# A change to a kernel

A Trainium2 kernel in raw Bass. Each change is traced through the code before it is run; then its result is given, and at the end why.

## The inputs

From the reference program:

~~~python
D_MODEL = 1024
BATCH = 1
SEQ = 512
DEPTH = 2
GRID_W = 64
CTX_LEN = 256
N_MIXERS = 2
N_ATTN_LAYERS = (DEPTH + N_MIXERS - 1) // N_MIXERS
N_RET_LAYERS = DEPTH // N_MIXERS
HEAD_DIM = 64
N_HEADS = D_MODEL // HEAD_DIM
N_KV_HEADS = N_HEADS // 4
GQA_GROUP = N_HEADS // N_KV_HEADS
WINDOW = 128
ATTN_BLOCK = 128
ATTN_PROJ = (N_HEADS + 2 * N_KV_HEADS) * HEAD_DIM
RET_HEADS = D_MODEL // 256
RET_QK_DIM = D_MODEL // RET_HEADS
RET_V_DIM = 2 * D_MODEL // RET_HEADS
RET_VWIDTH = 2 * D_MODEL
RET_CHUNK = 128
RET_PROJ = 2 * D_MODEL + 2 * RET_VWIDTH
D_FF = -(-8 * D_MODEL // (3 * 256)) * 256
ROPE_BASE = 10000.0
EPS = 1e-6
NEG_INF = -1e30
HY_WIDTH = D_MODEL // 4
HY_GROUPS = 4
ATT_WIDTH = D_MODEL // 2
ATT_HEADS = 4
ATT_HEAD_DIM = ATT_WIDTH // (2 * ATT_HEADS)
POOL_WINDOWS = (2, 4, 8, 16)
POOL_WIDTH = D_MODEL - HY_WIDTH - ATT_WIDTH
POOL_GROUP = POOL_WIDTH // len(POOL_WINDOWS)
IN_WIDTH = 3 * HY_WIDTH + 3 * ATT_WIDTH + POOL_WIDTH
ROPE_THETA = 500000.0
def setup_inputs(seed=0):
    out = dict(first_inputs(seed))
    for name, value in second_inputs(seed + 1).items():
        if name != "x":
            out[name + "_2"] = value
    return out
def setup_inputs(seed=0):
    import zlib
    import numpy as np
    out = dict(_drawn_inputs(seed))
    spreads = {}
    factors = {'norm1_g': 4.291,
     'norm2_g': 4.164,
     'attn_q_norm': 8.0,
     'attn_k_norm': 8.0,
     'attn_sink': 8.0,
     'ret_gn_g': 6.874,
     'hy_conv_b_2': 3.981,
     'hy_fb1_2': 5.807,
     'hy_freq1_2': 5.002,
     'hy_fb2_2': 4.341,
     'hy_freq2_2': 5.056,
     'att_lq1_2': 8.0,
     'att_lk1_2': 4.78,
     'att_lk2_2': 9.41,
     'att_subln_g_2': 3.531,
     'pool_b_2': 7.455,
     'pool_scale_2': 3.926,
     'moe_bgc_2': 5.582,
     'moe_bgf_2': 28.236,
     'ple_bg_2': 27.55,
     'att_lq2_2': 3.278}
    for name, (base, spread) in spreads.items():
        noise = np.random.default_rng([zlib.crc32(name.encode()), seed]).standard_normal(out[name].shape)
        drawn = base * np.exp(spread * noise) if base else spread * noise
        out[name] = jnp.asarray(drawn.astype(out[name].dtype))
    for name, factor in factors.items():
        out[name] = (out[name] * factor).astype(out[name].dtype)
    return out
~~~

## The kernel

This version passes the check below. Parts that the changes do not touch are left out, as marked.

~~~python
import itertools
import math
from contextlib import ExitStack
import numpy as np
import concourse.bass as bass
from concourse import mybir
from concourse.alu_op_type import AluOpType as ALU
F32 = mybir.dt.float32
F32R = mybir.dt.float32r
ACT = mybir.ActivationFunctionType
AX = mybir.AxisListType
P = 128
D = 1024
S = 512
L = 256
T_ALL = S + L
# ... lines 17 to 32 left out
NB = 13056
NR = 18432
# ... lines 35 to 64 left out
    def then_inc(self, sem, by):
        return self
NOTHING = Nothing()
class Engine:
    def __init__(self, e):
        self.e, self.met, self.at = e, {}, ()
    def wait_ge(self, sem, value):
        if self.met.get(sem.name, 0) < value:
            self.met[sem.name] = value
            if self.e is not None:
                self.e.wait_ge(sem, value)
    def matmul(self, o, w, x, first, last):
        return NOTHING if self.e is None else self.e.matmul(o, w, x, start=first, stop=last)
    def transpose(self, o, x, ident):
        return NOTHING if self.e is None else self.e.transpose(o, x, ident)
    def activation(self, *a, **k):
        return NOTHING if self.e is None else self.e.activation(*a, **k)
    def tensor_copy(self, *a):
        return NOTHING if self.e is None else self.e.tensor_copy(*a)
    def tensor_tensor(self, *a):
        return NOTHING if self.e is None else self.e.tensor_tensor(*a)
# ... lines 86 to 116 left out
    def value_load(self, x, low, high):
        return 0 if self.e is None else self.e.value_load(x, min_val=low, max_val=high)
# ... lines 119 to 123 left out
    def done(self, *events, by=1):
        self.n += by
        for event in events:
            self.table[event] = self.n
        return self.sem, by
    def mark(self, event):
        self.table[event] = self.n
    def at(self, event):
        return self.sem, self.value(event)
    def value(self, event):
        return self.table[event] if self.sure else self.table.get(event, 0)
    def now(self):
        return self.sem, self.n
class Ring:
    def __init__(self, aps):
        self.aps, self.n, self.place, self.back, self.before = aps, 0, {}, {}, ()
# ... lines 140 to 145 left out
    def of(self, name):
        return self.aps[self.place.get(name, 0) % len(self.aps)]
# ... lines 148 to 150 left out
    def give(self, name, *counts):
        self.back[self.place.get(name, -1)] = counts
    def behind(self, name, q):
        return self.back.get(self.place[name] + 1 + q - len(self.aps), ())
def build(nc, io, out):
    ctx = ExitStack()
    with ctx:
        def sb(name, shape, dt=F32):
            return ctx.enter_context(nc.sbuf_tensor(name, shape, dt))
# ... lines 160 to 166 left out
        XF = sb("XF", [P, NX])
        rt_at = nc.sbuf_base
        xf_at = rt_at - 4 * NX
        RT = sb("RT", [P, NR], F32R)
        RTX = nc.alloc_sbuf_tensor_at("RTX", [P, NR], F32, offset=rt_at)
        RTF = RT[:, :].bitcast(F32)
        bf_at = nc.sbuf_base
        BF = sb("BF", [P, NB])
        BFR = nc.alloc_sbuf_tensor_at("BFR", [P, NB], F32R, offset=bf_at)
        RAW = sb("RAW", [P, 2, UB * P])
# ... lines 177 to 192 stand in the diff
        PSF = PS[:, :, :].rearrange("p a b -> p (a b)")
        XS = [XF[:, 0:4096].rearrange("p (k t) -> p k t", k=8), XF[:, 4096:6144].rearrange("p (k t) -> p k t", k=8)]
        class Pair:
            def __init__(self, at, tiles, n):
                def view(t, a):
                    return t[:, a:a + tiles * n].rearrange("p (k t) -> p k t", k=tiles)
                self.hi, self.lo = view(RT, at), view(RT, at + tiles * n)
# ... lines 200 to 203 left out
        HS = [Pair(0, 8, S), Pair(8192, 8, L)]
        XP = [(0, 0, S), (1, S, L)]
        XO = XP[:1]
        pe_done, act_done, dve_done, pool_done = (signal("s_" + n) for n in ("pe", "act", "dve", "pool"))
        prm_in, x_in, zero_out, placed, result_out = (signal(n) for n in ("l_prm", "l_x", "l_zero", "l_sc", "l_out"))
# ... lines 209 to 214 left out
        bank = ring([PS[:, i, :] for i in range(8)])
# ... lines 216 to 221 left out
        def scr(i, n=512):
            return SCR[:, i, 0:n]
# ... lines 224 to 227 left out
        class Weights:
            def __init__(self):
# ... lines 230 to 232 left out
                self.parts = [(WH[:, i, :], WL[:, i, :]) for i in range(3)] + [
                    (RT[:, a:a + 1024], RT[:, a + 1024:a + 2048]) for a in (13312, 15360, 16384)]
# ... lines 235 to 283 left out
        def hi_upto(act, event, last=len(UNITS)):
            while W.high < len(UNITS):
# ... lines 286 to 295 left out
                act.activation(hi, W.raw_aps[W.raw[u]], ACT.Copy).then_inc(*act_done.done(("hi", u)))
        def lo_upto(pool, event, last=len(UNITS)):
            while W.next_low < len(UNITS):
# ... lines 299 to 307 left out
                pool.tensor_tensor(lo, W.raw_aps[W.raw[u]], hi.bitcast(F32), ALU.subtract).then_inc(*pool_done.done(("lo", u)))
# ... lines 309 to 325 left out
        def act_constants(act, name, place, at, event):
            src = io[name]
            act.dma_start(BF[:, at:at + src.shape[1]], src).then_inc(*const_in[place].done(event, by=16))
        def take_bank(pe, name, n=512):
            o = bank.take(name)[:, 0:n]
            for count in bank.empty(name):
                pe.wait_ge(*count)
            return o
        def pe_project(pe, key, kt, parts, x, ready=None):
            outs = [take_bank(pe, key + (j,), n) for j, _, n in parts]
# ... lines 336 to 351 left out
        def pe_project_pair(pe, keys, parts, ready):
            outs = [[take_bank(pe, key + (j,), n) for j, _, n in parts] for key in keys]
            assert W.b == UB
            us = []
            for i, k in itertools.product(range(len(parts)), range(8)):
                j = parts[i][0]
                for z, key in enumerate(keys):
# ... lines 359 to 365 left out
                    three(pe, outs[z][i], [x[:, k * P:(k + 1) * P] for x in unit], h_pair(k, j), k == 0, k == 7, events)
        def pe_outputs(pe, key, kt, parts, x, ready, order=None):
            order = order or range(kt)
            outs = [[take_bank(pe, key + (m, j), n) for j, _, n in parts] for m in range(2)]
# ... lines 370 to 386 left out
        def three(pe, o, w, x, first, last, events=()):
            pe.matmul(o, w[0], x[0], first, False)
            pe.matmul(o, w[0], x[1], False, False)
            m = pe.matmul(o, w[1], x[0], False, last)
            if events:
                m.then_inc(*pe_done.done(*events))
# ... lines 393 to 396 left out
        def pe_tokens(pe, key, tl, us):
            j, c = (0, tl * P) if tl < 4 else (1, (tl - 4) * P)
            o = take_bank(pe, key)
            for k in range(8):
                w = [x.rearrange("p (k c) -> p k c", k=4)[:, k % 4, :] for x in us[k // 4]]
                three(pe, o[:, 0:256], HS[j].pair(k, c, P), w, k == 0, k == 7, [key] if k == 7 else ())
        sq_ring = ring([scr(4), scr(5), scr(6)])
# ... lines 404 to 455 left out
        def dve_norm_lo(dve, s, k, j, n, B):
# ... lines 457 to 459 left out
            dve.scalar_tensor_tensor(HS[j].lo[:, k, :], h, B[:, k:k + 1], HS[j].hf[:, k, :], ALU.add, ALU.subtract).then_inc(
# ... lines 461 to 469 left out
        def pool_norm(pool, s, k, j, n):
# ... lines 471 to 474 left out
            pool.tensor_tensor(HS[j].lo[:, k, :], h, HS[j].hf[:, k, :], ALU.subtract).then_inc(
# ... lines 476 to 561 left out
        def pe_ada(pe):
            pe.wait_ge(*prm_in.at("all"))
# ... lines 564 to 583 left out
        def act_start(act):
            act.dma_start(PRM[:, :], io["prm"]).then_inc(*prm_in.done(by=16))
            act.dma_start(IDT[:, :], io["ident"]).then_inc(*prm_in.done("all", by=16))
            act.dma_start(XF[:, :], io["xt"]).then_inc(*x_in.done("x", by=16))
            act.wait_ge(*prm_in.at("all"))
# ... lines 589 to 592 left out
            act.activation(IDR[:, :], IDT[:, :], ACT.Copy).then_inc(*act_done.done("idr"))
        def act_ada_row(act, b):
            act.wait_ge(*pe_done.at(("ada", 8 * b + 7)))
            act.activation(ada_row(b), ada_sums(b), ACT.Copy).then_inc(*act_done.done(("ada", b)))
# ... lines 597 to 623 left out
        def dve_ada(dve):
# ... lines 625 to 635 left out
            dve.wait_ge(*prm_in.at("all"))
# ... lines 637 to 747 left out
        def pe_project_to(pe, outs, key, kt, parts, x, ready, ks=None):
# ... lines 749 to 803 left out
        def act_keys(act, m):
# ... lines 805 to 807 left out
            act.activation(KHH[0:64, 2 * m, :], f[0:64, :], ACT.Copy).then_inc(*act_done.done())
            act.activation(KHH[64:128, 2 * m + 1, :], f[64:128, :], ACT.Copy).then_inc(*act_done.done(("khi", m)))
            act.activation(KHH[64:128, 2 * m, :], f[0:64, :], ACT.Copy).then_inc(*act_done.done())
            act.activation(KHH[0:64, 2 * m + 1, :], f[64:128, :], ACT.Copy).then_inc(*act_done.done(("keys", m)))
        def pool_keys(pool, m):
# ... lines 813 to 816 left out
            for r in (0, 64):
                for h in (0, 64):
                    g = 2 * m + h // 64
                    pool.wait_ge(*pool_done.now())
                    pool.tensor_tensor(KLL[r:r + 64, g, :], f[h:h + 64, :], KHF[h:h + 64, g, :], ALU.subtract).then_inc(
                        *pool_done.done(("keys", m)))
            pool.wait_ge(*pool_done.now())
        def act_queries(act, g, m):
# ... lines 825 to 827 left out
            if g:
                act.wait_ge(*pe_done.at(("st", g - 1, len(TILES) - 1)))
            act.activation(QS[0:64, m, :], fin(i)[0:64, :], ACT.Copy).then_inc(*act_done.done())
            act.activation(QS[64:128, 2 + m, :], fin(i)[64:128, :], ACT.Copy).then_inc(*act_done.done(("queries", g, m)))
        def pool_queries(pool, g, m):
# ... lines 833 to 835 left out
            pool.tensor_tensor(QS[64:128, m, :], f[0:64, :], QF[0:64, m, :], ALU.subtract).then_inc(*pool_done.done())
            pool.wait_ge(*pool_done.now())
            pool.tensor_tensor(QS[0:64, 2 + m, :], f[64:128, :], QF[64:128, 2 + m, :], ALU.subtract).then_inc(
# ... lines 839 to 909 left out
        def pe_scores(pe, g, t):
# ... lines 911 to 924 left out
            pe.matmul(o, KLL[:, g, c:c + P], QS[:, :, q:q + P], False, True).then_inc(*pe_done.done(("st", g, t)))
# ... lines 926 to 1049 left out
        def act_att(act):
            act.wait_ge(*const_in["c_a"].at("c_l0"))
            act.activation(MSR, MSK, ACT.Copy).then_inc(*act_done.done())
            act.wait_ge(*dve_done.at("sides"))
            act.activation(ONER, SM[:, 960:1088], ACT.Copy).then_inc(*act_done.done("masks"))
# ... lines 1055 to 1122 left out
        def act_exp(act, g, t):
            if t >= 4:
                act.wait_ge(*pe_done.at(("pv", g, t - 4)))
            act.wait_ge(*pe_done.at(("st", g, t)))
            act.activation(PTB[t % 4], PS[:, t % 3, :], ACT.Exp, scale=0.125).then_inc(*act_done.done(("exp", g, t)))
        def act_sums(act, g, blk):
# ... lines 1129 to 1132 left out
            act.activation(REC[0:64, :], acc[b:b + 64, 0:256], ACT.Copy).then_inc(*act_done.done())
            act.activation(REC[64:128, :], acc[b:b + 64, 256:512], ACT.Copy).then_inc(*act_done.done(("den", g, blk)))
        def act_fold(act, g, blk):
# ... lines 1136 to 1139 left out
            act.activation(o.hi[:, :, c:c + P], SV[blk % 2].rearrange("p (a q) -> p a q", a=2), ACT.Copy).then_inc(
# ... lines 1141 to 1224 left out
        def pool_diagonals(pool, g, blk):
            c = 4 * blk
            eye = IDT[:, :].unsqueeze(1).to_broadcast([P, 4, P])
            pool.wait_ge(*dve_done.at(("arg", g, blk)))
            n = 6 * g + blk - 2
            if n >= 0:
                pool.wait_ge(*pe_done.at(("st", n // 6, LAST[n % 6])))
# ... lines 1232 to 1234 left out
        def pool_sink(pool, g, blk):
            c = 4 * blk
            eye = IDT[:, :].unsqueeze(1).to_broadcast([P, 4, P])
# ... lines 1238 to 1285 left out
        def pool_fold(pool, g, blk):
            o, c = OP[g][0 if blk < 4 else 1], blk * P - (0 if blk < 4 else S)
            pool.wait_ge(*act_done.at(("o", g, blk)))
            pool.tensor_tensor(o.lo[:, :, c:c + P], SV[blk % 2].rearrange("p (a q) -> p a q", a=2), o.hf[:, :, c:c + P],
                               ALU.subtract).then_inc(*pool_done.done(("o", g, blk)))
        A_PAIR = [Pair(12288, 4, S), Pair(16384, 4, L)]
        act_ring = ring([scr(0), scr(1), scr(2), scr(3)])
        ZERO = BF[:, 12544:13056]
# ... lines 1294 to 1310 left out
        def act_ff(act, s, i, parts, before, following, square):
            rms_act(act, s, parts, AB[i][1][1], before)
            act_table(act, ACT.Silu)
            for c, nf in enumerate(CHUNKS):
                for f in range(nf):
                    if s == "ff0":
                        act_zero_rows(act, sum(CHUNKS[:c]) + f)
                        if c == 0 and f == 1:
                            act.wait_ge(*const_in["c_f"].at("crow"))
                            act.activation(BF[:, 9088:11136], BF[:, 9088:11136], ACT.Silu).then_inc(*act_done.done("crow"))
# ... lines 1321 to 1329 left out
                    for j, _, n in parts:
# ... lines 1331 to 1333 left out
                        act.activation(A_PAIR[j].hi[:, f, :], act_ring.of((s, c, f, j))[:, 0:n], ACT.Copy).then_inc(
# ... lines 1335 to 1343 left out
        def act_zero_rows(act, n):
            if n == 0:
                act.wait_ge(*dve_done.at("zero"))
            if n < NQ:
                for z in range(2):
                    act.dma_start(HD[n * P:n * P + P, 512 * z:512 * z + 512], ZERO).then_inc(*zero_out.done("all", by=16))
# ... lines 1350 to 1385 left out
        def pool_ff(pool, s, i, parts, before):
            rms_pool(pool, s, parts, before)
            for c, nf in enumerate(CHUNKS):
                for f in range(nf):
                    for j, _, n in parts:
                        lo_upto(pool, (s, "gate", c, f, j))
                    for j, _, n in parts:
                        pool.wait_ge(*act_done.at((s, "act", c, f, j)))
                        pool.tensor_tensor(A_PAIR[j].lo[:, f, :], act_ring.of((s, c, f, j))[:, 0:n], A_PAIR[j].hf[:, f, :],
                                           ALU.subtract).then_inc(*pool_done.done((s, "act", c, f, j)))
                        act_ring.give((s, c, f, j), pool_done.now())
                        lo_upto(pool, (s, "up", c, f, j))
                for m in range(8):
                    for j, _, n in parts:
                        lo_upto(pool, (s, "out", c, m, j))
# ... lines 1401 to 1410 stand in the diff
        lg, e1, e2, e3, e4 = (cpad[0][:, 8 * z:8 * z + 8] for z in range(5))
        lgL, lgS, nlb = (cpad[0][:, 40 + 4 * z:44 + 4 * z] for z in range(3))
        OS = [scr(e) for e in range(4)]
        turn_ring = ring([(scr(4), scr(5)), (scr(6), scr(7))])
        gate_ring = ring([scr(4), scr(5), scr(6), scr(7)])
        RR = scr(8)
        def ret_qk():
            return [(isk, m) for isk in range(2) for m in range(2)]
        def pe_ret(pe):
            rms_pe(pe, "ret", XP)
            for h in range(4):
                for isk, m in ret_qk():
                    parts = XP if isk else XO
                    if h or isk:
                        pe_project(pe, ("rqk", h, isk, m), 8, parts, h_pair, h_ready("ret") if h == 0 and m == 0 else None)
                    elif m == 0:
                        pe_project_pair(pe, [("rqk", 0, 0, 0), ("rqk", 0, 0, 1)], XO, h_ready("ret"))
                for half in range(2):
                    us = [next_unit(pe), next_unit(pe)]
                    for tl in range(6):
# ... lines 1431 to 1450 stand in the diff
                        name = ("rmean", "rvar")[m]
                        o = take_bank(pe, (name, h))
                        pe.wait_ge(*dve_done.at((name, h)))
                        pe.matmul(o, MEAN[512][:, :], RR, True, True).then_inc(*pe_done.done((name, h)))
                if h == 3:
# ... lines 1456 to 1461 stand in the diff
                for isk, m in ret_qk():
                    hi_upto(act, ("rqk", h, isk, m, 0))
                    if isk:
# ... lines 1465 to 1474 stand in the diff
                lf = lg[:, h:h + 1]
                act.wait_ge(*dve_done.at(("M1", h)))
                act.activation(M1, M1, ACT.Exp).then_inc(*act_done.done(("M1", h)))
                if h:
                    act.wait_ge(*dve_done.at(("st", h - 1, 5)))
# ... lines 1480 to 1494 stand in the diff
                    if h:
                        act.wait_ge(*pool_done.at(("ry", h - 1, e)))
                    act.activation(OS[e], bank.of(("ro", h, e)), ACT.Copy).then_inc(*act_done.done(("ro", h, e)))
                    bank.give(("ro", h, e), act_done.now())
# ... lines 1499 to 1510 left out
                for e in range(4):
# ... lines 1512 to 1519 left out
                    for z in ((), (0, 1), (2,), (3,))[e]:
# ... lines 1521 to 1523 left out
                        act.activation(YP.hi[:, z, :], OS[z], ACT.Copy).then_inc(*act_done.done(("ry", h, z)))
# ... lines 1525 to 1531 left out
        def dve_ret(dve):
# ... lines 1533 to 1536 left out
            for h in range(4):
                own()
                for isk, m in ret_qk():
                    key = ("rqk", h, isk, m, 0)
                    s1, s2 = turn_ring.take(key)
                    for count in turn_ring.empty(key):
                        dve.wait_ge(*count)
                    dve.wait_ge(*pe_done.at(key))
                    ps = bank.of(key)
                    dve.tensor_tensor(s1, ps, RC[:, m, :], ALU.mult).then_inc(*dve_done.done())
# ... lines 1547 to 1552 stand in the diff
                    v, w = M1[:, a:a + n], MT[:, 0:n]
                    dve.tensor_scalar(v, DIF[:, a:a + n], 0.0, lg[:, h:h + 1], ALU.max, ALU.mult).then_inc(*dve_done.done())
                    dve.tensor_scalar(w, DIF[:, a:a + n], 0.0, nlb[:, h:h + 1], ALU.min, ALU.mult).then_inc(*dve_done.done())
# ... lines 1556 to 1561 stand in the diff
                    dve.wait_ge(*pe_done.at(("rs", h, j)))
                    if h:
                        dve.wait_ge(*pe_done.at(("ro", h - 1, 3)))
# ... lines 1565 to 1570 stand in the diff
                    dve.tensor_tensor(RR, OS[0] if e == 1 else RR, OS[e], ALU.add).then_inc(*dve_done.done(("rmean", h)))
                dve.wait_ge(*pe_done.at(("rmean", h)))
                for e in range(4):
                    dve.tensor_tensor(OS[e], OS[e], bank.of(("rmean", h)), ALU.subtract).then_inc(*dve_done.done(("rc", h, e)))
                bank.give(("rmean", h), dve_done.now())
# ... lines 1576 to 1605 left out
        def dve_decays(dve, dl, own):
# ... lines 1607 to 1629 left out
            dve.tensor_scalar(lgL, lg[:, 0:4], float(L), None, ALU.mult).then_inc(*dve_done.done())
# ... lines 1631 to 1634 left out
        def pool_ret(pool):
            rms_pool(pool, "ret", XP, "ff0")
            for h in range(4):
                for isk, m in ret_qk():
                    key = ("rqk", h, isk, m, 0)
                    lo_upto(pool, key)
                    s1, s2 = turn_ring.of(key)
# ... lines 1642 to 1659 stand in the diff
                        lo_upto(pool, ("rg", h, 2, 0))
                    pool.wait_ge(*act_done.at(("ry", h, e)))
                    if h:
                        pool.wait_ge(*pe_done.at(("y used", h - 1)))
                    pool.tensor_tensor(YP.lo[:, e, :], OS[e], YP.hf[:, e, :], ALU.subtract).then_inc(
# ... lines 1665 to 1669 left out
        def pe_layer_norm(pe, s):
            o = take_bank(pe, ("mu", s))
# ... lines 1672 to 1676 left out
        def pe_variance(pe, s):
            o = take_bank(pe, ("mean", s, 0))
# ... lines 1679 to 1691 left out
        def dve_layer_norm(dve, s, g, b, before):
            dve.wait_ge(*pe_done.at(("mu", s)))
            dve.wait_ge(*dve_done.now())
            for k in range(8):
                dve.tensor_tensor(X[:, k, :], X[:, k, :], bank.of(("mu", s)), ALU.subtract).then_inc(*dve_done.done(("c", s, k)))
# ... lines 1697 to 1712 left out
        COS2, SIN2 = BF[:, 0:512], BF[:, 512:1024]
        ICN = BF[:, 1024:2048].rearrange("p (a t) -> p a t", a=2)
        ALT = BF[:, 2048:2049]
        pw, lq, wg = BF[:, 2056:2312], BF[:, 2312:2568], BF[:, 2568:2728]
        VK = BF[:, 2728:6824].rearrange("p (a b c) -> p a b c", a=4, b=2)
        q2 = BF[:, 6824:8872].rearrange("p (a t) -> p a t", a=4)
        k2 = BF[:, 8872:10920].rearrange("p (a t) -> p a t", a=4)
        vv = BF[:, 10920:12968].rearrange("p (a t) -> p a t", a=4)
        WIN = BF[:, 6824:8872].rearrange("p (a t) -> p a t", a=4)
        ZT = BF[0:33, 8872:9384]
        fws = BF[0:33, 9384:9448], BF[0:64, 9448:9512]
        fw3 = BF[0:64, 9512:10024]
        uflat = XF[:, 0:3096]
        uh = uflat.rearrange("p (a t) -> p a t", a=6)
        YF = [RTX[:, a + 256 * m:a + 256 * m + 256] for a in (8192, 12288) for m in range(4)]
# ... lines 1728 to 1734 left out
        HID = [(scr(0)[0:64, :], scr(1)[0:64, :]), (scr(2)[0:64, :], scr(3)[0:64, :])]
        FILT, FSQ = [scr(4), scr(6)], [scr(5), scr(7)]
        ROT = [(scr(0), scr(1)), (scr(2), scr(3))]
        CONV = scr(8)
        POOLED = [(scr(4), scr(5), scr(6)), (scr(7), scr(8), scr(4))]
        FTV, FTT = XF[:, 5144:5656], XF[:, 5656:5912]
        HYO = [k2[:, 2, :], k2[:, 3, :]]
        AT2, ON, ORR = [scr(5), scr(7)], [scr(4), scr(6)], [scr(8), scr(8), scr(8), scr(1)]
        OM = [PS[:, b, :] for b in (1, 1, 5, 6)]
        AR = [RTX[:, a + 512 * q:a + 512 * q + 512] for a, n in ((16384, 4), (10240, 2), (14336, 2)) for q in range(n)]
# ... lines 1745 to 1762 left out
        def pe_mix(pe, i):
# ... lines 1764 to 1768 left out
            for m in range(2, 6):
                pe_project(pe, ("u", i, m), 8, XO, h_pair)
                if m == 2:
                    take_bank(pe, ("fsum", i))
# ... lines 1773 to 1777 left out
            for half in range(2):
                us = [next_unit(pe), next_unit(pe)]
                for tl in range(4):
                    pe_tokens(pe, ("vt2", i, half, tl), tl, us)
                pe_done.mark(("unit", W.u - 1))
                pe_done.mark(("unit", W.u))
            for c in range(2):
                for k in range(4):
                    o = take_bank(pe, ("vkT", i, c, k))
                    pe.wait_ge(*dve_done.at(("vT", i)))
                    pe.transpose(o[:, 0:P], vT[:, c, k * P:k * P + P], IDT[:, :]).then_inc(*pe_done.done(("vkT", i, c, k)))
            for c in range(2):
                o = take_bank(pe, ("pw", i, c))
# ... lines 1791 to 1797 left out
        def pe_hidden(pe, i, z, x):
            o = take_bank(pe, ("fh", i, z))
# ... lines 1800 to 1802 left out
        def pe_filter(pe, i, k):
            o = take_bank(pe, ("fk", i, k))
# ... lines 1805 to 1851 left out
        def pe_late_head(pe, i, m):
            pe.wait_ge(*(act_done.at(("vn", i)) if m == 3 else act_done.at(("qk", i, 3))))
            for k in range(8):
                w = next_block(pe)
                events = [("qk", i, m, 0)] if k == 7 else []
                three(pe, PS[:, 0, :], w, HS[0].pair(k), k == 0, k == 7, events + left())
        def pe_attention2(pe, i):
# ... lines 1859 to 1862 left out
            for it in range(18):
                if it < 16:
# ... lines 1865 to 1867 left out
                    for c in range(2):
# ... lines 1869 to 1872 left out
                        pe.matmul(PS[:, 4 + (2 * it + c) % 4, :], q2[64 * c:64 * c + 64, h, blk * P:blk * P + P],
                                  k2[64 * c:64 * c + 64, h, :], True, True).then_inc(*pe_done.done(("s2", i, it, c)))
# ... lines 1875 to 1933 left out
        def act_put(act, i, k, x, *counts):
            for count in counts:
                act.wait_ge(*count)
            act.activation(Y2.hi[:, k, :], x, ACT.Copy).then_inc(*act_done.done(("y", i, k)))
        def act_mix(act, i):
            act.wait_ge(*const_in["c_a"].at(("c_2", i)))
            act.activation(WG[:, 0, :], wg, ACT.Copy).then_inc(*act_done.done(("wg", i)))
            act.wait_ge(*zero_out.at("all"))
            act_table(act, ACT.Sin)
            act_hidden(act, i, 0)
            for m in range(6):
                hi_upto(act, ("u", i, m, 0))
                act.wait_ge(*pe_done.at(("u", i, m, 0)))
                act.activation(uh[:, m, 1:513], bank.of(("u", i, m, 0)), ACT.Copy).then_inc(*act_done.done(("u", i, m)))
# ... lines 1948 to 1957 left out
            for half in range(2):
                for tl in range(4):
# ... lines 1960 to 1962 left out
                    act.activation(vv[:, tl, half * 256:half * 256 + 256], bank.of(key)[:, 0:256], ACT.Copy).then_inc(
# ... lines 1964 to 1966 left out
            for c in range(2):
                for k in range(4):
                    o = bank.of(("vkT", i, c, k))[:, 0:P]
                    act.wait_ge(*pe_done.at(("vkT", i, c, k)))
                    act.activation(VK[:, k, 0, c * P:c * P + P], o, ACT.Copy).then_inc(*act_done.done())
                    act.activation(VK[:, k, 1, c * P:c * P + P], o, ACT.Copy).then_inc(*act_done.done(("vk", i)))
# ... lines 1973 to 1983 left out
            for it in range(18):
# ... lines 1985 to 1994 left out
                if it == 0:
                    act.wait_ge(*pe_done.at(("alt", i)))
                    act.activation(vn[0:1, :], PS[0:1, 0, :], ACT.Copy).then_inc(*act_done.done(("vn", i)))
# ... lines 1998 to 2028 left out
        def act_forward(act, i, n):
# ... lines 2030 to 2033 left out
            act.activation(FTV[:, 256 * cs:256 * cs + 256], forward_bank(n)[:, 0:256], ACT.Copy).then_inc(
# ... lines 2035 to 2048 left out
        def act_rot(act, i, m, x, last=len(UNITS)):
# ... lines 2050 to 2054 left out
            act.activation(rot_set(m)[0], x, ACT.Copy).then_inc(*act_done.done(("qk", i, m)))
        def act_turned(act, i, h, j):
# ... lines 2057 to 2059 left out
            act.activation(AT2[j % 2], turn_bank(h, j), ACT.Copy).then_inc(*act_done.done(("aT", i, h, j)))
        def act_output(act, i, h):
# ... lines 2062 to 2064 left out
            act.activation(o, PS[:, 3, :], ACT.Copy).then_inc(*act_done.done(("oc", i, h)))
# ... lines 2066 to 2074 left out
        def dve_mix(dve, i):
# ... lines 2076 to 2135 left out
            for it in range(18):
                if it < 16:
                    q, z = 2 * (it % 2), 4 + 2 * (it % 2)
                    dve.wait_ge(*pe_done.at(("s2", i, it, 1)))
# ... lines 2140 to 2179 left out
        def dve_frequencies(dve, i, m):
# ... lines 2181 to 2191 left out
            dve.tensor_tensor(YF[m], YF[m], FTT, ALU.subtract).then_inc(*dve_done.done())
# ... lines 2193 to 2237 left out
        def dve_rot(dve, i, m):
            s1, s2 = rot_set(m)
            dve.wait_ge(*act_done.at(("qk", i, m)))
            dve.stream_shuffle(s2, s1, SW8).then_inc(*dve_done.done(("qk", i, m)))
        def dve_pooling(dve, i, c):
# ... lines 2243 to 2274 left out
            dve.tensor_tensor(R, R, raw, ALU.subtract).then_inc(*dve_done.done(("pm", i, c)))
# ... lines 2276 to 2281 left out
        def pool_put(pool, i, k, x):
            pool.wait_ge(*act_done.at(("y", i, k)))
            pool.tensor_tensor(Y2.lo[:, k, :], x, Y2.hf[:, k, :], ALU.subtract).then_inc(*pool_done.done(("y", i, k)))
        def pool_rot(pool, i, m, last=len(UNITS)):
            s1, s2 = rot_set(m)
            lo_upto(pool, ("qk", i, m, 0), last)
            pool.wait_ge(*dve_done.at(("qk", i, m)))
            pool.tensor_tensor(s1, s1, COS2, ALU.mult).then_inc(*pool_done.done())
            pool.tensor_tensor(s2, s2, SIN2, ALU.mult).then_inc(*pool_done.done())
            pool.wait_ge(*pool_done.now())
            pool.tensor_tensor((q2 if m < 4 else k2)[:, m % 4, :], s1, s2, ALU.add).then_inc(*pool_done.done(("qk", i, m)))
        def pool_mix(pool, i):
            pool.wait_ge(*act_done.at(("wg", i)))
            pool.tensor_tensor(WG[:, 1, :], wg, WG[:, 0, :].bitcast(F32), ALU.subtract).then_inc(*pool_done.done(("wg", i)))
# ... lines 2296 to 2298 left out
            for m in range(6):
                lo_upto(pool, ("u", i, m, 0))
                if m >= 2:
# ... lines 2302 to 2305 left out
                    pool.tensor_tensor(VK[:, k, 1, 256:512], a, b, ALU.subtract).then_inc(*pool_done.done(("vk", i, k)))
# ... lines 2307 to 2433 left out
        def act_route(act, i):
            act_table(act, ACT.Exp)
            act.wait_ge(*pe_done.at(("lg", i)))
            act.activation(LGS[0:20, :], bank.of(("lg", i))[0:20, :], ACT.Copy).then_inc(*act_done.done(("lg", i)))
            bank.give(("lg", i), act_done.now())
            for z in range(2):
                act.wait_ge(*const_in[f"pt{z}"].at(("pt", i)))
                act.activation(PT.hi[:, z, :], PTS[z], ACT.Copy).then_inc(*act_done.done(("pt", i, z)))
# ... lines 2442 to 2457 left out
        def act_tokens(act, i, tl):
            act.wait_ge(*pe_done.at(("tk", i, tl, 1)))
            act.activation(TOK[tl][:, 512:1024], bank.of(("tk", i, tl, 1)), ACT.Copy).then_inc(*act_done.done(("tk", i, tl)))
# ... lines 2461 to 2623 left out
        def pool_route(pool, i):
            for z in range(2):
                pool.wait_ge(*act_done.at(("pt", i, z)))
                pool.tensor_tensor(PT.lo[:, z, :], PTS[z], PT.hf[:, z, :], ALU.subtract).then_inc(*pool_done.done(("pt", i, z)))
# ... lines 2628 to 2630 left out
            pool.wait_ge(*zero_out.at("all"))
# ... lines 2632 to 2690 left out
        def act_copy(act, i, n, u):
            wait_copy(act, i, n, u)
            act.activation(copies(n, u)[2], ALL[:, bass.ds(act.at[n] + 1024 * u, 1024)], ACT.Copy).then_inc(
# ... lines 2694 to 2825 left out
        def act_turn_block(act, i, n):
            if n == 1:
                act.wait_ge(*dve_done.at(("x", ("ln2", i), 7)))
            for z in range(2):
# ... lines 2830 to 2832 left out
                act.activation(XT[n % 2][:, 4 * z:4 * z + 4, :], bank.of(("xt", i, n, z)).rearrange("p (k t) -> p k t", k=4),
                               ACT.Copy).then_inc(*act_done.done(("xt", i, n, z)))
# ... lines 2835 to 2848 left out
        def act_way_out(act, i, n):
            if n >= 2:
                act.wait_ge(*ob_out[n % 2].at(("ob", i, n - 2)))
            for z in range(2):
                act.wait_ge(*pe_done.at(("eo", i, n, z)))
                act.activation(OB[n % 2][:, 512 * z:512 * z + 512], bank.of(("eo", i, n, z)), ACT.Copy).then_inc(
# ... lines 2855 to 2917 left out
        def sp_result(sp):
            for tl in range(4):
                for z, done in enumerate((act_done, pool_done)):
                    sp.wait_ge(*done.at(("out", tl)))
                    sp.dma_start(out[:, 4 * z:4 * z + 4, tl * P:tl * P + P], X[:, 4 * z:4 * z + 4, tl * P:tl * P + P]
                                 ).then_inc(*result_out.done("all", by=16))
            sp.wait_ge(*result_out.at("all"))
        def dve_experts(dve, i):
# ... lines 2926 to 2946 left out
            def centre(tl):
# ... lines 2948 to 2950 left out
                dve.tensor_tensor(tokens(tl), tokens(tl), mu, ALU.subtract).then_inc(*dve_done.done(("c2", i, tl)))
# ... lines 2952 to 2972 left out
        def dve_gates(dve, i):
            for tl in range(4):
                for c, w in enumerate((w1, w2)):
                    dve.tensor_scalar(GATE[2 * tl + c], IDT[:, :], w[:, tl:tl + 1], None, ALU.mult).then_inc(
# ... lines 2977 to 3126 left out
    tl = np.linspace(0.0, 1.0, S, dtype=f)[:, None]
# ... lines 3128 to 3209 left out
    for n, (at, w) in PCOLS.items():
# ... lines 3211 to 3256 left out
        g[f"c_f{i}"] = cat([c2["c_f"], _top(a["hy_fw1_2"][i]), _top(a["hy_fw2_2"][i]), _top(a["hy_fw3_2"][i])], 1)
    g.update({k: v for k, v in c2.items() if k not in ("c_2", "c_f")})
    return {k: np.ascontiguousarray(v) for k, v in g.items()}
def kernel(**inputs):
    import numpy as _np
# ... lines 3262 to 3268 stand in the diff
        io[name] = nc.dram_tensor(f"in_{name}", v.shape, mybir.dt.from_np(v.dtype), kind="ExternalInput").ap()
    out = nc.dram_tensor("out_0", (P, 8, S), F32, kind="ExternalOutput").ap()
    build(nc, io, out)
    r = _run(nc, [arrays], core_ids=[0])
    got = r.results[0]["out_0"]
    return got.transpose(2, 1, 0).reshape(1, S, D)
~~~

## The check

Each version is built for the chip and then run in the instruction-level simulator with its race detector on. The run must end, and the outputs must be finite and agree with the reference within bounds. A version can fail by a data race, a semaphore race, a deadlock, NaN or inf, wrong values, a read of memory that it has not written, or a refusal by the build. The simulator fills memory that was never written with NaN and refuses most reads of bytes that still belong to an earlier tile.

## Change 1, to the kernel above

~~~diff
--- before.py
+++ after.py
@@ -177,16 +177,19 @@
         WH = sb("WH", [P, 3, UB * P], F32R)
         WL = sb("WL", [P, 3, UB * P], F32R)
         ALL = nc.alloc_sbuf_tensor_at("ALL", [P, (nc.sbuf_base - xf_at) // 4], F32, offset=xf_at)
+        scr_at = nc.sbuf_base
+        SCR = sb("SCR", [P, 9, 512])
         PRM = sb("PRM", [P, NPRM])
+        SCRR = nc.alloc_sbuf_tensor_at("SCRR", [P, 9, 512], F32R, offset=scr_at)
         IDT = sb("IDT", [P, P])
         MEAN = {n: sb(f"MEAN{n}", [P, P]) for n in (128, 512, 1024)}
         BD64 = sb("BD64", [P, P])
         SM = sb("SM", [P, 1100])
-        SCR = sb("SCR", [P, 9, 512])
         IDR = sb("IDR", [P, P], F32R)
         TBL = sb("TBL", [P, 64])
         PLACE = sb("PLACE", [P, 8], mybir.dt.uint32)
         WG = sb("WG", [P, 2, 160], F32R)
+        VL = sb("VL", [P, 3072], F32R)
         HD = nc.dram_tensor("placed_in", (NQ * P, D), F32, kind="Internal").ap()
         OD = nc.dram_tensor("placed_out", (NQ * P, D), F32, kind="Internal").ap()
         PS = ctx.enter_context(nc.psum_tensor("PS", [P, 8, 512], F32))
@@ -1401,10 +1404,14 @@
         RC = BF[:, 0:1024].rearrange("p (a t) -> p a t", a=2)
         RS = BF[:, 1024:2048].rearrange("p (a t) -> p a t", a=2)
         DIF = BF[:, 2048:2944]
-        qR = BF[:, 2944:3968].rearrange("p (a t) -> p a t", a=2)
-        kR = BF[:, 3968:5504].rearrange("p (a t) -> p a t", a=2)
-        vR = BF[:, 5504:8576].rearrange("p (a t) -> p a t", a=6)
-        ST = BF[:, 8576:11648].rearrange("p (a t) -> p a t", a=6)
+        def in_tiles(t, at, a, n):
+            return t[:, at:at + a * n].rearrange("p (a t) -> p a t", a=a)
+        qH, qHF = in_tiles(BFR, 2944, 2, S), in_tiles(BF, 2944, 2, S)
+        kH, kHF = in_tiles(BFR, 3968, 2, T_ALL), in_tiles(BF, 3968, 2, T_ALL)
+        vH, vHF, vLow = in_tiles(BFR, 5504, 6, 512), in_tiles(BF, 5504, 6, 512), in_tiles(VL, 0, 6, 512)
+        sH, sHF = in_tiles(BFR, 8576, 6, 512), in_tiles(BF, 8576, 6, 512)
+        sLow, ST = in_tiles(RT, 12288, 6, 512), in_tiles(RTX, 12288, 6, 512)
+        kcLow = in_tiles(BFR, 12544, 2, L)
         M1 = BF[:, 11648:12544]
         CX, CY, MT = XF[:, 4096:4736], XF[:, 4736:5376], XF[:, 5376:5888]
         YP = Pair(12288, 4, S)
@@ -1431,20 +1438,16 @@
                         pe_tokens(pe, ("rv", h, half, tl), tl, us)
                     pe_done.mark(("unit", W.u - 1))
                     pe_done.mark(("unit", W.u))
-                for j in range(6):
-                    o = take_bank(pe, ("rs", h, j))
-                    for d in range(2):
-                        pe.wait_ge(*pool_done.at(("rqk", h, 0, d, 0)))
-                        pe.wait_ge(*(pool_done if j < 4 else act_done).at(("rqk", h, 1, d, int(j >= 4))))
-                        t = pe.matmul(o, kR[:, d, j * P:j * P + P], qR[:, d, :], d == 0, d == 1)
-                    t.then_inc(*pe_done.done(("rs", h, j)))
+                    if half == 0:
+                        pe_ret_scores(pe, h)
                 for e in range(4):
                     o = take_bank(pe, ("ro", h, e))
                     for j in range(6):
-                        pe.wait_ge(*dve_done.at(("st", h, j)))
-                        pe.wait_ge(*act_done.at(("rv", h, e // 2, j)))
-                        t = pe.matmul(o, vR[:, j, e * P:e * P + P], ST[:, j, :], j == 0, j == 5)
-                    t.then_inc(*pe_done.done(("ro", h, e)))
+                        pe.wait_ge(*pool_done.at(("st", h, j)))
+                        pe.wait_ge(*dve_done.at(("rv", h, e // 2, j)))
+                        c = e * P
+                        three(pe, o, (vH[:, j, c:c + P], vLow[:, j, c:c + P]), (sH[:, j, :], sLow[:, j, :]), j == 0, j == 5,
+                              [("ro", h, e)] if j == 5 else ())
                 for m in range(4):
                     pe_project(pe, ("rg", h, m), 8, XO, h_pair)
                     if m < 2:
@@ -1456,6 +1459,42 @@
                     pe_done.mark(("h used", "ret"))
                 pe_outputs(pe, ("ret", "out", h), 4, XO, lambda k, j: YP.pair(k), lambda k, j: [pool_done.at(("ry", h, k))])
                 pe_done.mark(("y used", h))
+        def pe_ret_scores(pe, h):
+            for j in range(6):
+                o, c = take_bank(pe, ("rs", h, j)), j * P
+                for d in range(2):
+                    pe.wait_ge(*dve_done.at(("rlo", h, 0, d)))
+                    pe.wait_ge(*dve_done.at(("rlo", h, 1, d) if j < 4 else ("kc", h, d)))
+                    low = rot_low(1, d)[1][:, c:c + P] if j < 4 else kcLow[:, d, c - S:c - S + P]
+                    three(pe, o, (kH[:, d, c:c + P], low), (qH[:, d, :], rot_low(0, d)[1]), d == 0, d == 1,
+                          [("rs", h, j)] if d else ())
+        def rot_low(isk, m):
+            n = 2 * isk + m
+            return scr(n), SCRR[:, n, :]
+        def act_rot_high(act, h, isk, m):
+            act.wait_ge(*pool_done.at(("rqk", h, isk, m, 0)))
+            act.activation((kH if isk else qH)[:, m, 0:S], rot_low(isk, m)[0], ACT.Copy).then_inc(
+                *act_done.done(("rhi", h, isk, m)))
+        def dve_rot_low(dve, h, isk, m):
+            f, low = rot_low(isk, m)
+            dve.wait_ge(*act_done.at(("rhi", h, isk, m)))
+            dve.tensor_tensor(low, f, (kHF if isk else qHF)[:, m, 0:S], ALU.subtract).then_inc(*dve_done.done(("rlo", h, isk, m)))
+        def act_ret_scores(act, h):
+            for j in range(6):
+                act.wait_ge(*dve_done.at(("st", h, j)))
+                act.activation(sH[:, j, :], ST[:, j, :], ACT.Copy).then_inc(*act_done.done(("st", h, j)))
+        def pool_ret_scores(pool, h, js):
+            for j in js:
+                pool.wait_ge(*act_done.at(("st", h, j)))
+                pool.tensor_tensor(sLow[:, j, :], ST[:, j, :], sHF[:, j, :], ALU.subtract).then_inc(*pool_done.done(("st", h, j)))
+        def dve_ret_values(dve, h, half):
+            c = half * 256
+            for tl in range(6):
+                key = ("rv", h, half, tl)
+                dve.wait_ge(*act_done.at(key))
+                dve.tensor_tensor(vLow[:, tl, c:c + 256], bank.of(key)[:, 0:256], vHF[:, tl, c:c + 256], ALU.subtract).then_inc(
+                    *dve_done.done(key))
+                bank.give(key, dve_done.now())
         def act_ret(act):
             rms_act(act, "ret", XP, AB[1][0][1], "ff0")
             for h in range(4):
@@ -1465,10 +1504,11 @@
                         act.wait_ge(*pe_done.at(("rqk", h, 1, m, 1)))
                         if h:
                             act.wait_ge(*pe_done.at(("rs", h - 1, 5)))
-                        act.activation(kR[:, m, S:T_ALL], bank.of(("rqk", h, 1, m, 1))[:, 0:L], ACT.Copy).then_inc(
+                        act.activation(kH[:, m, S:T_ALL], bank.of(("rqk", h, 1, m, 1))[:, 0:L], ACT.Copy).then_inc(
                             *act_done.done(("rqk", h, 1, m, 1)))
-                        bank.give(("rqk", h, 1, m, 1), act_done.now())
                         hi_upto(act, ("rqk", h, 1, m, 1))
+                    if (isk, m) != (0, 0):
+                        act_rot_high(act, h, *((0, 0) if not isk else (0, 1) if not m else (1, 0)))
                 if h == 0:
                     act.wait_ge(*dve_done.at("e1"))
                     act.activation(e2, e1, ACT.Exp).then_inc(*act_done.done("e2"))
@@ -1480,15 +1520,17 @@
                 act.activation(CX, DIF[:, 256:896], ACT.Exp, scale=lf, bias=lgL[:, h:h + 1]).then_inc(*act_done.done())
                 act.activation(CY, DIF[:, 256:896], ACT.Exp, scale=nlb[:, h:h + 1], bias=lgS[:, h:h + 1]).then_inc(
                     *act_done.done(("CY", h)))
+                act_rot_high(act, h, 1, 1)
                 for half in range(2):
                     for tl in range(6):
                         hi_upto(act, ("rv", h, half, tl))
                         act.wait_ge(*pe_done.at(("rv", h, half, tl)))
                         if h:
                             act.wait_ge(*pe_done.at(("ro", h - 1, 3)))
-                        act.activation(vR[:, tl, half * 256:half * 256 + 256], bank.of(("rv", h, half, tl))[:, 0:256],
+                        act.activation(vH[:, tl, half * 256:half * 256 + 256], bank.of(("rv", h, half, tl))[:, 0:256],
                                        ACT.Copy).then_inc(*act_done.done(("rv", h, half, tl)))
-                        bank.give(("rv", h, half, tl), act_done.now())
+                    if half == 0:
+                        act_ret_scores(act, h)
                 hi_upto(act, ("rv", h, 1, 5))
                 for e in range(4):
                     act.wait_ge(*pe_done.at(("ro", h, e)))
@@ -1547,6 +1589,14 @@
                     dve.tensor_tensor(s2[0:64, :], ps[64:128, :], RS[64:128, m, :], ALU.mult).then_inc(*dve_done.done())
                     dve.tensor_tensor(s2[64:128, :], ps[0:64, :], RS[0:64, m, :], ALU.mult).then_inc(*dve_done.done(key))
                     bank.give(key, dve_done.now())
+                    if isk:
+                        key = ("rqk", h, 1, m, 1)
+                        dve.wait_ge(*act_done.at(key))
+                        dve.wait_ge(*(pe_done.at(("rs", h - 1, 5)) if h else zero_out.at("all")))
+                        dve.tensor_tensor(kcLow[:, m, :], bank.of(key)[:, 0:L], kHF[:, m, S:T_ALL], ALU.subtract).then_inc(
+                            *dve_done.done(("kc", h, m)))
+                        bank.give(key, dve_done.now())
+                        dve_rot_low(dve, h, 0, m)
                 if h == 0:
                     dve_decays(dve, dl, own)
                 for a, n in ((0, 512), (512, 384)):
@@ -1556,6 +1606,9 @@
                     own()
                     dve.tensor_tensor(v, v, w, ALU.add).then_inc(*dve_done.done(("M1", h)))
                     own()
+                for m in range(2):
+                    dve_rot_low(dve, h, 1, m)
+                dve_ret_values(dve, h, 0)
                 for j in range(6):
                     dec = M1[:, 384 - P * j:896 - P * j] if j < 4 else CX[:, 128 - P * (j - 4):640 - P * (j - 4)]
                     dve.wait_ge(*pool_done.at(("M2", h)))
@@ -1565,6 +1618,7 @@
                     dve.scalar_tensor_tensor(ST[:, j, :], bank.of(("rs", h, j)), 0.0625, dec, ALU.mult, ALU.mult).then_inc(
                         *dve_done.done(("st", h, j)))
                     bank.give(("rs", h, j), dve_done.now())
+                dve_ret_values(dve, h, 1)
                 for e in range(1, 4):
                     dve.wait_ge(*act_done.at(("ro", h, e)))
                     own()
@@ -1642,18 +1696,20 @@
                     pool.wait_ge(*dve_done.at(key))
                     if h:
                         pool.wait_ge(*pe_done.at(("rs", h - 1, 5)))
-                    pool.tensor_tensor((kR if isk else qR)[:, m, 0:S], s1, s2, ALU.add).then_inc(*pool_done.done(key))
+                    pool.tensor_tensor(rot_low(isk, m)[0], s1, s2, ALU.add).then_inc(*pool_done.done(key))
                     turn_ring.give(key, pool_done.now())
                     if isk:
                         lo_upto(pool, ("rqk", h, 1, m, 1))
                 for half in range(2):
                     for tl in range(6):
                         lo_upto(pool, ("rv", h, half, tl))
+                        if (half, tl) == (0, 2):
+                            pool.wait_ge(*act_done.at(("M1", h)))
+                            pool.tensor_tensor(M1[:, 384:512], M1[:, 384:512], IDT[:, :], ALU.add).then_inc(*pool_done.done())
+                            pool.wait_ge(*act_done.at(("CY", h)))
+                            pool.tensor_tensor(CX, CX, CY, ALU.add).then_inc(*pool_done.done(("M2", h)))
                     if half == 0:
-                        pool.wait_ge(*act_done.at(("M1", h)))
-                        pool.tensor_tensor(M1[:, 384:512], M1[:, 384:512], IDT[:, :], ALU.add).then_inc(*pool_done.done())
-                        pool.wait_ge(*act_done.at(("CY", h)))
-                        pool.tensor_tensor(CX, CX, CY, ALU.add).then_inc(*pool_done.done(("M2", h)))
+                        pool_ret_scores(pool, h, range(6))
                 lo_upto(pool, ("rg", h, 1, 0))
                 for e in range(4):
                     if e == 2:
@@ -3262,7 +3318,7 @@
     import concourse.bacc as _bacc
     from concourse.bass_utils import run_bass_kernel_spmd as _run
     a = {k: _np.asarray(v) for k, v in inputs.items()}
-    nc = _bacc.Bacc("TRN2", target_bir_lowering=False, num_devices=1)
+    nc = _bacc.Bacc("TRN2", target_bir_lowering=False, num_devices=1, dynamic_dma_scratch_size=4096)
     arrays, io = {}, {}
     for name, v in layouts(a).items():
         arrays[f"in_{name}"] = v
~~~

### Trace

1. Hunks in order.
   - Allocations: SCR moves ahead of PRM. SCRR is an F32R alias of SCR at `scr_at`. VL adds 3072 words.
   - Ret views: qH, kH, vH, sH sit in BFR at the old qR, kR, vR, ST places. ST and sLow share RT 12288:15360. kcLow is BF 12544:13056. vLow is VL.
   - pe_ret: scores move between the two value halves. Scores and outputs use `three`.
   - New helpers split q, k, scores and values into high and low.
   - act_ret: kH copy, four `act_rot_high` calls, vH, `act_ret_scores`. Two `bank.give` lines leave.
   - dve_ret: kcLow, rot lows, value lows, and the two gives.
   - pool_ret: the rotated sum goes to scr(0..3), M2 moves to tl 2, score lows are added.
   - Bacc: `dynamic_dma_scratch_size=4096`.

2. Does the space hold? VL takes 3072*4 = 12288 bytes. Trn2 leaves about 208 KiB per partition after a 16 KiB descriptor carveout, per the Trainium skill's SBUF page. Going from 16384 to 4096 frees 12288 bytes, so growth nets to 0. The old total cannot be formed (NX and NPRM are left out), but it fitted. Whether a smaller ring suffices for the Pool DMAs rests on lines left out.

3. Aliases. `scr_at` is read immediately before `SCR = sb(...)`, as rt_at and bf_at are. The tensors ahead of SCR are whole 4096-byte blocks, and SM (4400 bytes) now follows it, so no padding shifts the alias. ALL's length is computed before SCR, so it is unchanged.

4. View sizes. qH is 2944+1024=3968; kH is 3968+1536=5504; vH ends at 8576; sH at 11648, where M1 starts and runs to 12544; kcLow is 12544+512=13056=NB. sLow is 12288+3072=15360, inside NR. h pairs end at 12288. All fit.

5. kcLow lies on ZERO, which the row DMAs read. At h=0 DVE runs `dve.wait_ge(*(... zero_out.at("all")))`, the full count. The DMAs are issued in ff0, earlier on Act, so this neither races nor blocks on anything in ret. For h>0 the wait is rs(h-1,5), the last PE reader.

6. ST/sLow against YP (12288:16384). Head h writes ST[0] after `pe_done.at(("rs", h, j))`. PE reaches rs(1,0) after the out projection of head 0, and the TensorE page states that matmuls complete in order, so YP reads are over. For h=0 the same argument covers A_PAIR. In the other direction, Act writes YP.hi only after its four waits on ro(h,e); each ro consumed all six sLow tiles. YP.lo follows Act's `("ry", h, e)`. Does weight part 3 (13312:15360) enter in ret? Slot selection is left out. YP already covers those bytes there, which settles only the tail of a head.

7. ST becomes sLow in place. DVE writes ST, Act waits `dve_done ("st",h,j)` and writes sH, Pool waits `act_done ("st",h,j)`, reads ST and sHF, and writes the same elements; PE waits Pool. sH of head 1 is written by Act after ro(0,3), which follows Pool's reads. At h=0, sH overwrites the crow bytes only after DVE's st(0,j), the old writing point.

8. scr(0..3) now holds rotations and OS. Head 0: Pool's write follows DVE's turn, its own ff0 ring reads, and all norm work it and DVE have issued. Head 1: Pool's rot write follows `pe_done rs(0,5)` for the PE reads of lows and, in program order, its waits on `act_done ("ry",0,e)`; those follow the Act and DVE uses of OS. Pool's own reads of OS[e] and later writes cover the same partitions, so the same core handles both. Act's OS[e] write in head h follows ro(h,e), thus after rs(h,5) read the low parts.

9. Rotation chain: Pool sum, Act high, DVE low in place, PE. qH/kH overwrite of head h-1 data: `act_rot_high` waits Pool's rqk, and Pool waited rs(h-1,5). PE waits only `dve_done`; that follows `act_done ("rhi",...)`, so kH and qH are covered. Context columns go through `("kc", h, d)`, after Act's copy. Slices: j=4 gives kcLow 0:128, j=5 gives 128:256, j=3 gives low 384:512.

10. Removed waits. PE no longer waits Act's rqk(…,1) or Act's rv. DVE's kc and rv each wait that Act event first. vLow of head 1 is written after Act's rv(1,…), which waited ro(0,3), the last vLow reader.

11. Banks. Takes from a head's start: rqk 1..6, rv half 0 7..12, rs 13..18, rv half 1 19..24, ro 25..28. rs0 needs take 5, rs1 take 6 (given by kc), rs2 take 7 (rv tl0, given by `dve_ret_values(h,0)`), rs5 take 10. DVE issues those before its first rs wait, so no circle. rv half 1 tl0 needs take 11, tl2 needs 13 (rs0), tl5 needs 16 (rs3), all given by st. ro0 needs 17, ro2 needs 19, rg3 needs 24, given by `dve_ret_values(dve, h, 1)`. Act and DVE reads of one bank are serialised, so no collision.

12. Deadlock over engine order. Act (0,1): rhi(0,0) waits Pool's first sum, which waits DVE, which waits PE. At h=0 the paired projection needs both units; `hi_upto` of (0,1) runs before rhi(0,0), so PE can finish. Act (1,0): copy, then rhi(0,1). DVE (1,0): turn, kc waits Act's copy, rlo(0,0) waits rhi(0,0), already issued earlier by Act. Act (1,1): rhi(1,0). Then M1: DVE writes M1 before asking for rhi(1,1), and Act runs M1, CX, CY, then rhi(1,1). No cycle.

13. Score phase: PE rs needs rlo and kc. DVE values half 0 need Act rv half 0, which need PE rv half 0. Pool gives M2 after tl 2, before its score lows. Act's scores wait st, Pool's wait Act's. `rs(0..5)` precede half 1 on PE, so nothing in them needs half 1's units. The last head is identical.

14. Operand rules. All new matmul inputs are F32R views written by engines. Pool touches SBUF only. `dve_ret_values` and kc take one PSUM input each. `three` starts only at d==0 or j==0 and marks only its last matmul.

15. Values: hi*hi, hi*lo and lo*hi for scores and outputs; the 0.0625 scale stays. The split keeps more bits than hi*hi alone would. CX is rewritten for head 1 only after `dve_done st(0,5)`.

16. No fault follows from the printed lines. The riskiest access is sLow/ST over YP; Act's waits on `("ro", h, e)` and DVE's on `("rs", h, j)` close it. What remains open is the weight slots in RT and the smaller descriptor ring, both on lines left out. The forecast is that it passes.

Verdict before the run: it passes the check (chance of passing: 80 in 100).

### Result

The version read memory that it had not written, or went out of bounds.

~~~text
RuntimeError: Attempt to read data for sbuf tensor BF (id: 9) accessed memory that's potentially conflicting with
  - BFR_50 (line 175, 
~~~

## Trying a fix

The message, cut after "line 175,", refuses a read through BF of bytes that conflict with BFR_50. Line 175 allocates BFR over BF. Change 1 writes the high parts through `qH`, `kH`, `vH` and `sH`, all views of BFR, then reads them through `qHF`, `kHF`, `vHF` and `sHF`, built on BF. At head 0, Act writes `kH[:, m, S:T_ALL]`; after its event DVE reads `kHF` for `kcLow`. Bytes and semaphores agree, but the reading tensor is not the last writer. A repair must read F32 through BFR itself, as `RTF` and `WG[:, 0, :].bitcast(F32)` do for their tensors. All four views carry the slip; mending their definitions covers every use. `ST` and `rot_low` read each value through the tensor that wrote it.

~~~diff
--- before.py
+++ after.py
@@ -1407,8 +1407,9 @@
         def in_tiles(t, at, a, n):
             return t[:, at:at + a * n].rearrange("p (a t) -> p a t", a=a)
-        qH, qHF = in_tiles(BFR, 2944, 2, S), in_tiles(BF, 2944, 2, S)
-        kH, kHF = in_tiles(BFR, 3968, 2, T_ALL), in_tiles(BF, 3968, 2, T_ALL)
-        vH, vHF, vLow = in_tiles(BFR, 5504, 6, 512), in_tiles(BF, 5504, 6, 512), in_tiles(VL, 0, 6, 512)
-        sH, sHF = in_tiles(BFR, 8576, 6, 512), in_tiles(BF, 8576, 6, 512)
+        BFRF = BFR[:, :].bitcast(F32)
+        qH, qHF = in_tiles(BFR, 2944, 2, S), in_tiles(BFRF, 2944, 2, S)
+        kH, kHF = in_tiles(BFR, 3968, 2, T_ALL), in_tiles(BFRF, 3968, 2, T_ALL)
+        vH, vHF, vLow = in_tiles(BFR, 5504, 6, 512), in_tiles(BFRF, 5504, 6, 512), in_tiles(VL, 0, 6, 512)
+        sH, sHF = in_tiles(BFR, 8576, 6, 512), in_tiles(BFRF, 8576, 6, 512)
         sLow, ST = in_tiles(RT, 12288, 6, 512), in_tiles(RTX, 12288, 6, 512)
         kcLow = in_tiles(BFR, 12544, 2, L)
~~~

Every F32 read of the high parts now goes through BFR, the tensor that wrote them, at the same addresses and shapes, so the refusal should go. No space, count or semaphore changes. The refusal may have hidden a later fault: in the in-place writes over `ST` and `scr`, in the weight slots of RT, or in the smaller descriptor ring, all partly on left-out lines. The printed waits cover the first, so a pass is likely. Chance of passing: 82 in 100.

The patched version failed with a data race.

~~~text
RaceCondition: Single-core race (core 0)
WRITE(SCR) without proper synchronization with prior op READ(SCR) which is Pool instruction #287, but this WRITE is only synchronized with Pool instructions through #286.
Prior Instruction I-34937 :  PL TensorTensor wait:S[s_act]>=569 out=[dt.float32r@RT_set+11520:[[18432, 128], [1, 256]]] in=[dt.float32@SCR_set+512:[[4608, 128], [1, 256]], dt.float32@RT_set+9472:[[18432, 128], [1, 256]]] op=AluOpType.subtract  update:S[s_pool]++1
Current Instruction I-34947 :  PL TensorTensor wait:S[s_dve]>=721 out=[dt.float32@SCR_set+512:[[4608, 128], [1, 512]]] in=[dt.float32@SCR_set+3072:[[4608, 128], [1, 512]], dt.float32@SCR_set+3584:[[4608, 128], [1, 512]]] op=AluOpType.add  update:S[s_pool]++1
~~~

### A second try, on top of the first

The BF refusal is gone; a race it hid now shows. The prior operation is Pool #287: it reads SCR+512, `scr(1)`, and RT+9472, and writes RT+11520. With `HS[1]` at 8192 those are tile 5 of hi and lo, so it is the subtract of `pool_norm`. The current one is Pool's sum for (isk, m) = (0, 1), writing `rot_low(0, 1)[0]`, again `scr(1)`. Its DVE wait of 721 proves Pool only through 286, and program order on Pool is not completion. Change 1 moved this sum from `qR` into `scr`, so step 8's appeal to issued norm work fails. Pool must await its own count before the sum, in the form `pool_keys` uses. One wait there covers all four destinations and, in later heads, Pool's reads of `OS`.

~~~diff
--- before.py
+++ after.py
@@ -1698,4 +1698,5 @@
                     if h:
                         pool.wait_ge(*pe_done.at(("rs", h - 1, 5)))
+                    pool.wait_ge(*pool_done.now())
                     pool.tensor_tensor(rot_low(isk, m)[0], s1, s2, ALU.add).then_inc(*pool_done.done(key))
                     turn_ring.give(key, pool_done.now())
~~~

The wait asks for every Pool increment issued so far, #287 included, and those depend on nothing later on Pool, so no circle arises. The other new writes are ordered: `ST` through `rs`, `sH` through `st`, `kcLow` through `rs` or `zero_out`, `vLow` through `ro`. What can still fail is an older reader of reused bytes on left-out lines, the RT weight slots, or the smaller descriptor ring at the later Pool DMAs. Chance of passing: 77 in 100.

The patched version passed the check.

The pass confirms both patches together: the views read through `BFR`, and Pool waits for its own work. The first patch only satisfies the checker; addresses, data and order are unchanged. The first try's sentence that the printed waits cover the in-place writes over `ST` and `scr` was false for `scr`: no printed wait covered Pool's own norm read of `scr(1)`. The second patch adds more order than needed: one wait before each head's first sum covers the norm reads and `OS`, while the later three order nothing further that overlaps. The patched version was not run on a chip.

## Why change 1 failed

The simulator refuses most SBUF reads that do not go through the tensor that last wrote the bytes; the first refusal and its disappearance bear this out. Before the change, `qR`, `kR`, `vR` and `ST` were all views of `BF`, and the rotated sum went to `BF`, away from `scr`.

The second rule is the race detector's: program order on Pool does not prove that an earlier Pool read is complete before a write to the same bytes. A wait, on Pool's own count or through another engine, or an explicit drain must cover that read.

By the code, only the checker objects to the names. Both start at `bf_at`, both elements have 4 bytes, and DVE waits for Act's completed write. In the reported race, read and write start at the same partition and cover all 128. By the Trainium skill's GPSIMD page each core serves the same 16 partitions in both and finishes its share of one before the next. So for this pair the second patch, too, supplies order that the detector asks for and that the chip, by that page, already keeps. The failing version on a chip was not run.

The trace in hindsight. Step 9 followed "Pool sum, Act high, DVE low in place, PE" by semaphores and never asked under which name DVE read the high part. Step 7 missed the same thing where it wrote "Pool waits `act_done ("st",h,j)`, reads ST and sHF". Step 10 settled `kc` and `rv` by order alone, step 3 checked only alias offsets, and step 4 only sizes. Step 16 was therefore false where it said that no fault follows from the printed lines.

Step 8 settled Pool's reuse of `scr(0..3)` at head 0 by "all norm work it and DVE have issued". The second run refused that: issued work is not completed work for the detector. The argument that "the same core handles both" describes the chip's cores and supplies no wait. The form to compare with was `pool.wait_ge(*pool_done.now())` in `pool_keys`.

Nearby code also showed the safe view: `RTF = RT[:, :].bitcast(F32)`, `hi.bitcast(F32)` and `WG[:, 0, :].bitcast(F32)`. By contrast, `ST` is written and read under `RTX`, and PE reads `sLow` under `RT` after Pool writes it. Step 11 slips twice without changing its outcome. Take 11 is tile 4 of `rv` half 0, given by `dve_ret_values(dve, h, 0)` and not by `st`. It also leaves out the takes for `rmean` and `rvar`: with them `rg` 3 is take 34 and needs take 26, which Act gives after `("ro", h, 1)`, and it is `rvar` that needs take 24. Step 3 is wrong that all tensors ahead of `SCR` are whole 4096-byte blocks: `BF` has 13056*4 = 52224 bytes, which is 12.75 of them, though it is a whole number of 32-byte units. The patched version's pass shows that the check found no fault in the weight slots or the smaller descriptor ring, which step 16 left open.

To carry over. When a change gives overlapping tensors two names to hold rounded and float32 views, list for each read the tensor name that last wrote those bytes. A `.bitcast` of the written tensor keeps its owner, while a separately allocated alias does not. When a result moves into a shared scratch tile, also find the wait that covers the writing engine's own last read of that tile.
